# A change to a kernel

A Trainium2 kernel in Tile for eight cores. Each change is traced through the code before it is run; then its result is given, and at the end why.

## The inputs

From the reference program:

~~~python
D_MODEL = 2048
BATCH = 1
SEQ = 512
DEPTH = 2
D_FOURIER = D_MODEL // 4
FOURIER_GROUP = 128
N_FOURIER_GROUPS = D_FOURIER // FOURIER_GROUP
D_DIFF = D_MODEL // 2
DIFF_HEAD_DIM = 128
DIFF_HALF_DIM = DIFF_HEAD_DIM // 2
N_DIFF_HEADS = D_DIFF // DIFF_HEAD_DIM
D_GMLP = D_MODEL - D_FOURIER - D_DIFF
GMLP_GROUP = 128
N_GMLP_GROUPS = D_GMLP // GMLP_GROUP
CHUNK = 128
SPLIT_SIZES = (D_FOURIER, D_FOURIER, D_DIFF, D_DIFF, D_DIFF, D_DIFF, D_GMLP, D_GMLP, D_GMLP)
D_IN = sum(SPLIT_SIZES)
N_BUCKETS = 32
MAX_DISTANCE = 128
Q_BLOCK = 128
EPS = 1e-6
kernel_name = "hybrid_fourier_diffattn_sgu_encoder"
_drawn_inputs = setup_float32
def setup_float32(seed: int = 0) -> dict:
    key = jax.random.key(0)
    ks = jax.random.split(key, 13)
    nrm = jax.random.normal
    x = nrm(ks[0], (BATCH, SEQ, D_MODEL), jnp.float32)
    w_in = nrm(ks[1], (DEPTH, D_MODEL, D_IN), jnp.float32) * D_MODEL ** -0.5
    pre_gain = 1.0 + 0.02 * nrm(ks[2], (DEPTH, D_MODEL), jnp.float32)
    post_gain = 1.0 + 0.02 * nrm(ks[3], (DEPTH, D_MODEL), jnp.float32)
    w_fourier = nrm(ks[4], (DEPTH, D_FOURIER, D_FOURIER), jnp.float32) * D_FOURIER ** -0.5
    lambda_qk = 0.1 * nrm(ks[5], (DEPTH, 4, DIFF_HALF_DIM), jnp.float32)
    diff_out_gain = 1.0 + 0.02 * nrm(ks[6], (DEPTH, D_DIFF), jnp.float32)
    sg_v_gain = 1.0 + 0.02 * nrm(ks[7], (DEPTH, D_GMLP), jnp.float32)
    w_spatial = nrm(ks[8], (DEPTH, N_GMLP_GROUPS, CHUNK, CHUNK), jnp.float32) * CHUNK ** -0.5
    b_spatial = 1.0 + 0.02 * nrm(ks[9], (DEPTH, N_GMLP_GROUPS, CHUNK), jnp.float32)
    w_out = nrm(ks[10], (DEPTH, D_MODEL, D_MODEL), jnp.float32) * D_MODEL ** -0.5
    rel_bias = 0.5 * nrm(ks[11], (N_BUCKETS, N_DIFF_HEADS), jnp.float32)
    return {"x": x, "w_in": w_in, "pre_gain": pre_gain, "post_gain": post_gain,
            "w_fourier": w_fourier, "lambda_qk": lambda_qk, "diff_out_gain": diff_out_gain,
            "sg_v_gain": sg_v_gain, "w_spatial": w_spatial, "b_spatial": b_spatial,
            "w_out": w_out, "rel_bias": rel_bias}
def setup_float32(seed=0):
    import zlib
    import numpy as np
    out = dict(_drawn_inputs(seed))
    spreads = {}
    factors = {}
    for name, (base, spread) in spreads.items():
        noise = np.random.default_rng([zlib.crc32(name.encode()), seed]).standard_normal(out[name].shape)
        drawn = base * np.exp(spread * noise) if base else spread * noise
        out[name] = __import__('jax').numpy.asarray(drawn.astype(out[name].dtype))
    for name, factor in factors.items():
        out[name] = (out[name] * factor).astype(out[name].dtype)
    return out
def setup_inputs():
    return {k: jnp.asarray(v).astype(jnp.bfloat16) for k, v in setup_float32(0).items()}
~~~

## The kernel

This version passes the check below. Parts that the changes do not touch are left out, as marked.

~~~python
import math
import numpy as np
import ml_dtypes
import concourse.bass as bass
from concourse import mybir
BF = mybir.dt.bfloat16
F32 = mybir.dt.float32
ACT = mybir.ActivationFunctionType
ALU = mybir.AluOpType
AX = mybir.AxisListType
GROUPS = [list(range(8))]
EPS = 1e-6
def input_shard_spec():
    return {}
def _consts():
# ... lines 16 to 20 left out
    rel = np.arange(1024) - 511
# ... lines 22 to 26 left out
    kc = np.concatenate([np.eye(128), cs[0], cs[1]], 1).astype(bf)
    oh = onehot[:32].astype(bf)
# ... lines 29 to 34 left out
    dft = np.stack([c, sn]).transpose(2, 0, 1, 3).reshape(128, 4096).astype(bf)
    return kc, oh, dft, selb.reshape(24, 384)
def kernel(tc, ins, outs):
    nc = tc.nc
    kc_np, oh_np, dft_np, selb_np = _consts()
    kc_d = nc.inline_tensor(kc_np, name="kconst")
# ... lines 41 to 44 left out
    gpid = nc.gpsimd.partition_id()
    x = ins["x"]
    w_in, w_out = ins["w_in"], ins["w_out"]
    with (
        tc.sbuf_pool(name="const", bufs=1) as cp,
        tc.sbuf_pool(name="work", bufs=2) as wp,
        tc.psum_pool(name="ps", bufs=1) as pp,
        tc.tile_pool(name="dram", bufs=1, space=bass.MemoryType.DRAM) as dp,
    ):
        def ct(shape, dt, name, tag=None, bufs=1):
            return cp.tile(shape, dt, name=name, tag=tag or name, bufs=bufs)
        def pmm(shape=(128, 512), dt=F32, tag="mm"):
# ... lines 57 to 69 stand in the diff
        for l in range(2):
            share = {"vu1": "wq0", "g21": "wtk0", "bg1": "wk0"}
            W.append({n: ct([128, 16, 256 if n == "tk" else 128], BF, f"w{n}{l}", tag=share.get(f"{n}{l}"))
# ... lines 73 to 80 stand in the diff
        hold = []
        def pace(d, n):
            if len(paced) >= n:
                behind(d, paced[-n])
            while hold:
                behind(d, hold.pop())
            paced.append(d)
# ... lines 88 to 93 left out
        def load_w(l, names):
            w = W[l]
            for n in names:
                if n in ("q", "k", "bg"):
                    load_cols(w[n], l, pid * 128 + {"q": 1024, "k": 2048, "bg": 4096}[n], 128)
                elif n == "tk":
                    v = w_in[l].rearrange("(t p) c -> p t c", p=128)
                    for h in range(2):
                        k = slice(h * 8, h * 8 + 8)
                        pace(nc.sync.dma_start(out=w[n][:, k, 0:128], in_=v[:, k, bass.ds(pid * 128 + 3072, 128)]), 4 - 2 * l)
                        pace(nc.sync.dma_start(out=w[n][:, k, 128:192], in_=v[:, k, bass.ds(pid * 64, 64)]), 4 - 2 * l)
                        pace(nc.sync.dma_start(out=w[n][:, k, 192:256], in_=v[:, k, bass.ds(pid * 64 + 5632, 64)]), 4 - 2 * l)
                elif n == "vu":
                    load_cols(w[n][:, :, 0:64], l, oth * 64 + 5632, 64)
                    load_cols(w[n][:, :, 64:128], l, pid * 64 + 5120, 64)
                else:
                    load_cols(w[n][:, :, 0:64], l, pid * 64 + 512, 64)
                    load_cols(w[n][:, :, 64:128], l, pid * 64 + 6144, 64)
        def load_wo(l):
            o = w_out[l]
            col = bass.ds(pid * 256, 256)
# ... lines 115 to 132 stand in the diff
        stg2 = ct([6, 128], BF, "stg2")
        oh = ct([32, 1024], BF, "oh", tag="fin")
        gq.dma_start(out=oh[:], in_=oh_d[:, :])
        gq.dma_start(out=stg2[0:2, :], in_=ins["pre_gain"][1].rearrange("(k p) -> k p", p=128)[bass.ds(gpid * 2, 2), :])
        gq.dma_start(out=stg2[2:4, :], in_=ins["post_gain"][0].rearrange("(k p) -> k p", p=128)[bass.ds(gpid * 2, 2), :])
        gq.dma_start(out=stg2[4:6, :], in_=ins["diff_out_gain"][:, bass.ds(gpid * 128, 128)])
        wf = ct([128, 2, 4, 64], BF, "wf")
        ws = ct([128, 2, 128], BF, "ws")
        bsr = ct([1, 2, 128], BF, "bsr")
        vgain = ct([128, 2, 64], BF, "vgain")
        pg1 = ct([128, 256], BF, "pg1")
        selb = ct([24, 3, 128], F32, "selb")
        gq.dma_start(out=selb[:], in_=selb_d[:, :].rearrange("p (n c) -> p n c", n=3))
        def small_loads(l):
            gq.dma_start(out=wf[:, l], in_=ins["w_fourier"][l].rearrange("(g p) c -> p g c", p=128)[:, :, bass.ds(gpid * 64, 64)])
            gq.dma_start(out=ws[:, l, :], in_=ins["w_spatial"][l, bass.ds(gpid // 2, 1), :, :].rearrange("a p q -> p (a q)"))
            gq.dma_start(out=bsr[:, l, :], in_=ins["b_spatial"][l, bass.ds(gpid // 2, 1), :])
            gq.dma_start(out=vgain[:, l, :], in_=ins["sg_v_gain"][l, bass.ds(gpid * 64, 64)].partition_broadcast(128))
        ones_bf = ct([128, 128], BF, "ones_bf")
        nc.vector.memset(ones_bf[:], 1.0)
        ones_f = ct([128, 128], F32, "ones_f")
# ... lines 154 to 161 left out
        identf = ct([128, 128], F32, "identf")
        nc.vector.tensor_copy(identf[:], ident)
        pvp = pmm((128, 16), BF)
        nc.tensor.transpose(pvp[:], stg[:], ident[0:16, 0:16])
        pv = ct([128, 22], F32, "pv")
        nc.vector.tensor_copy(pv[:, 0:16], pvp[:])
        def rsq(out, in_, scale):
            nc.scalar.activation(out, in_, ACT.Ln, scale=scale, bias=epst[0:in_.shape[0], :])
            nc.scalar.activation(out, out, ACT.Exp, scale=-0.5)
        rtok = [ct([128, 4], F32, f"rtok{l}") for l in range(2)]
        rbc = [ct([128, 512], F32, f"rbc{l}") for l in range(2)]
        xT = [ct([128, 16, 256], BF, f"xT{s}") for s in range(2)]
        hg = [ct([128, 8, 2, 256], BF, f"hg{s}", tag=f"xT{s}") for s in range(2)]
# ... lines 175 to 219 stand in the diff
            inc = cc.remote_dma_broadcast_einops(dst, src, remote_sem=cc.sems[i], repeat=pat)
            cc.wait_inc(cc.sems[i], inc, acquire=[dst])
        ov = outs[0][0].rearrange("(t p) (r f) -> p t r f", p=128, r=8)
        qT, kT, v, a, vs, vg, vu, gt, uvg, sown, yg, tk = ({} for _ in range(12))
        for l in range(2):
            qT[l] = ct([128, 512], BF, f"qT{l}", tag="qT")
            kT[l] = ct([128, 512], BF, f"kT{l}", tag="kT")
            tk[l] = ct([128, 4, 256], BF, f"tk{l}", tag="tk")
            v[l], a[l], vs[l] = tk[l][:, :, 0:128], tk[l][:, :, 128:192], tk[l][:, :, 192:256]
# ... lines 229 to 234 left out
        def feat(n, l, s, mid=None):
            ps = pmm((128, 256))
            for k in range(16):
                if mid and k in mid:
                    mid[k]()
                nc.tensor.matmul(ps[:], W[l][n][:, k, :], hT(l, k, s), start=(k == 0), stop=(k == 15))
            return ps
        def sl(s):
            return slice(s * 256, (s + 1) * 256)
        def p_k(l, s, mid=None):
            ps = feat("k", l, s, mid)
            nc.vector.tensor_tensor(kT[l][:, sl(s)], ps[:], rbc[l][:, sl(s)], op=ALU.mult)
        def p_q(l, s, mid=None):
            ps = feat("q", l, s, mid)
            nc.vector.scalar_tensor_tensor(qT[l][:, sl(s)], ps[:], 0.125, rbc[l][:, sl(s)], op0=ALU.mult, op1=ALU.mult)
        def p_tok(l, s):
            for t in (2 * s, 2 * s + 1):
                ps = pmm((128, 256))
                o = (t % 2) * 128
                for k in range(16):
                    nc.tensor.matmul(ps[:], hT(l, k, s)[:, o:o + 128], W[l]["tk"][:, k, :], start=(k == 0), stop=(k == 15))
                rt = rtok[l][:, t:t + 1]
                nc.vector.tensor_scalar(tk[l][:, t, :], ps[:], rt, None, op0=ALU.mult)
# ... lines 258 to 262 left out
        X = {}
        def op(name, eng, dur, deps, fn, alloc=(), free=(), lat=None, dma=0.0, boost=0.0):
            assert name not in ops, name
            ops[name] = dict(name=name, eng=eng, dur=dur, deps=list(deps), fn=fn, alloc=list(alloc), free=list(free),
                             lat=0.2 if lat is None else lat, dma=dma, boost=boost)
            return name
        def schedule():
            prio = {}
            users = {n: [] for n in ops}
            for n, o in ops.items():
                for d in o["deps"]:
                    users[d].append(n)
            for n in reversed(list(ops)):
# ... lines 276 to 282 stand in the diff
            out = []
            while left:
                best = {}
                for n, o in left.items():
                    if any(d not in fin for d in o["deps"]):
                        continue
                    t = efree.get(o["eng"], 0.0)
                    for d in o["deps"]:
# ... lines 291 to 294 left out
                    for tag, keys in want.items():
                        for x in range(len(keys)):
                            at = len(live[tag]) + x - SLOTS[tag]
# ... lines 298 to 327 left out
        def psn(key, tag="mm", shape=(128, 256), dt=F32):
            X[key] = pmm(shape, dt, tag)
            return X[key]
        NM = 0.1315
        def feat_ops(n, l, s, deps):
            key = f"{n}{l}{s}"
            for h in range(2):
                def fn(h=h):
                    if h == 0:
# ... lines 337 to 351 stand in the diff
                key = f"tok{l}{t}"
                for h in range(2):
                    def fn(h=h, key=key, o=(t % 2) * 128):
                        if h == 0:
# ... lines 356 to 369 stand in the diff
                nc.scalar.activation(X["sqo" + L][:], vu[l][0:64, sl(s)], ACT.Square)
            op("sqo" + L, "ACT", .31, ["vuev" + L], sqo_)
            def jv_():
                for t in (2 * s, 2 * s + 1):
                    jv = wp.tile([128, 64], BF, name="jv")
                    nc.vector.scalar_tensor_tensor(jv[:], vs[l][:, t, :], 1.0, vs[l][:, t, :], op0=ALU.mult, op1=ALU.mult, accum_out=sown[l][:, t:t + 1])
            op("jv" + L, "DVE", .28, tkd, jv_)
# ... lines 377 to 384 left out
            def vg_():
                for t in (2 * s, 2 * s + 1):
                    nc.vector.scalar_tensor_tensor(vg[l][:, t, :], vs[l][:, t, :], sown[l][:, t:t + 1], vgain[:, l, :], op0=ALU.mult, op1=ALU.mult)
            op("vg" + L, "DVE", .4, ["vrs" + L] + tkd, vg_)
        def gate_ops(l, s, h):
            L = f"{l}{s}{h}"
            n = ("g2", "bg")[h]
            g = gt[l][:, s, h, :]
            key = feat_ops(n, l, s, [f"hg{s}", f"ssp{s}"] if l else [])
            def ev():
# ... lines 395 to 401 stand in the diff
                nc.scalar.activation(xc[:], xc[:], ACT.Exp, scale=-1.0)
                nc.scalar.activation(xc[:], xc[:], ACT.Ln, bias=1.0)
                nc.scalar.activation(X["sg" + L][:], xc[:], ACT.Exp, scale=-1.0)
            op("gex" + L, "ACT", 1.2, ["gev" + L], ex, alloc=[("sg", "sg" + L)], free=["xc" + L])
            def g2_():
                nc.vector.tensor_tensor(g, g, X["sg" + L][:], op=ALU.mult)
                if h == 0:
                    nc.vector.tensor_tensor(g[64:128, :], g[64:128, :], vu[l][64:128, sl(s)], op=ALU.mult)
            op("gg" + L, "DVE", .53 if h == 0 else .2, ["gex" + L] + ([f"vuev{l}{s}"] if h == 0 else []), g2_, free=["sg" + L])
        def attn_ops(l, i):
            s, u = i // 2, i % 2
            L = f"{l}{i}"
            qs = slice(i * 128, (i + 1) * 128)
            def qk_():
                for c in range(2):
# ... lines 417 to 423 stand in the diff
                    if c == 0:
# ... lines 425 to 431 stand in the diff
                    (nl, nm), (p, sm) = X["nl" + L], X["p" + L]
                    nc.scalar.activation(p[:, c, :], nl[:, c, :], ACT.Exp, bias=nm[:, c:c + 1], scale=-1.0, accum_out=sm[:, c:c + 1])
                op(f"ex{L}{c}", "ACT", .71, [f"ttr{L}{c}"] + ([f"ex{L}0"] if c else []), ex, alloc=[] if c else [("p", "p" + L)], free=["nl" + L] if c else [])
            def dg_():
                sm = X["p" + L][1]
                nc.vector.reciprocal(sm[:], sm[:])
# ... lines 438 to 444 stand in the diff
                for kb in range(4):
                    for c in range(2):
                        nc.tensor.matmul(w[:, kb, :], p[:, c, kb * 128:(kb + 1) * 128], dg[:, c, :], start=(c == 0), stop=(c == 1))
            op("wt" + L, "PE", .53, ["dg" + L], wt_, alloc=[("lg", "wt" + L)], free=["p" + L, "dg" + L])
            def wts_():
                X["wts" + L] = wp.tile([128, 4, 128], BF, name="wts")
                nc.scalar.copy(X["wts" + L][:], X["wt" + L][:])
            op("wts" + L, "ACT", .48, ["wt" + L], wts_, alloc=[("wts", "wts" + L)], free=["wt" + L])
            def pv_():
                if u == 0:
# ... lines 455 to 461 stand in the diff
            def yac_():
                p = psn("yac" + L)
                for r in range(8):
                    nc.tensor.matmul(p[0:64, :], pq[l][:, r, :], uvg[l][:, r, sl(s)], start=(r == 0), stop=(r == 7))
                for u in range(2):
# ... lines 467 to 473 stand in the diff
            op("yacv" + L, "DVE", .34, ["yacp" + L, f"gg{L}0"], yacv, free=["yac" + L])
            pvs = [f"pv{l}{2 * s + u}" for u in range(2)]
            def sqb_():
                X["sqb" + L] = wp.tile([128, 256], BF, name="sqb")
                nc.scalar.activation(X["sqb" + L][:], X["o" + L][:], ACT.Square)
            op("sqb" + L, "ACT", .27, pvs, sqb_, free=["o" + L])
            def so_():
                nc.tensor.matmul(psn("bso" + L)[:], ones_bf[:], X["sqb" + L][:], start=True, stop=True)
            op("bso" + L, "PE", .14, ["sqb" + L], so_, alloc=[("mm", "bso" + L)])
# ... lines 483 to 489 stand in the diff
            op("ro" + L, "ACT", .82, ["bso" + L], ro_, free=["bso" + L])
            def yb_():
                X["ybt" + L] = wp.tile([128, 256], BF, name="yb")
                INS["yb", l, s] = nc.vector.tensor_tensor(X["ybt" + L][:], X["og" + L][:], X["ro" + L][:], op=ALU.mult)
            op("ybv" + L, "DVE", .34, ["og" + L, "ro" + L], yb_)
        def out_ops(l, s):
            L = f"{l}{s}"
            tag = "lg" if (l, s) == (1, 1) else "z"
            for h in range(2):
                for j in range(2):
                    def fn(h=h, j=j):
                        js = slice(j * 128, (j + 1) * 128)
                        if h == 0:
                            psn(f"z{L}{j}", tag)
                        for r in range(8):
# ... lines 505 to 511 stand in the diff
            x1s = lambda j: x1[:, j, sl(s)]
            def alloc_():
                if ("sq", s) not in X:
                    X["sq", s] = wp.tile([128, 2, 2, 256], BF, name="sqz", tag="sqz", bufs=2)
                return X["sq", s]
            for j in range(2):
                op(f"zsq{s}{j}", "ACT", .27, [f"out{L}1{j}"], lambda j=j: nc.scalar.activation(alloc_()[:, 0, j, :], X[f"z{L}{j}"][:], ACT.Square))
                op(f"zx{s}{j}", "DVE", .34, [f"out{L}1{j}", "resid"], lambda j=j: nc.vector.tensor_tensor(alloc_()[:, 1, j, :], X[f"z{L}{j}"][:], x1s(j), op=ALU.mult))
            def b_():
# ... lines 521 to 527 stand in the diff
            op(f"s1{s}", "DVE", .33, [f"stp{s}"], s1_, free=[f"stp{s}"])
        def chain2_ops(s):
            L = f"0{s}"
            def c1():
                nc.tensor.matmul(psn(f"rzp{s}")[:], selb[:, 0, :], ST[s][:], start=True, stop=True)
            op(f"rzp{s}", "PE", .6, [f"st{s}"], c1, alloc=[("mm", f"rzp{s}")])
            def rz_():
                X["rz", s] = wp.tile([128, 256], F32, name="rz_")
# ... lines 536 to 571 left out
            op(f"rtok{s}", "DVE", .07, [f"rtp{s}"], lambda: nc.vector.tensor_copy(rtok[1][:, 2 * s:2 * s + 2], X[f"rtp{s}"][:]), free=[f"rtp{s}"])
            for j in range(2):
                def tr(j=j):
                    p = psn(f"xt{s}{j}")
                    for u in range(2):
                        t = 2 * s + u
                        nc.tensor.transpose(p[:, u * 128:(u + 1) * 128], x1[:, j, t * 128:(t + 1) * 128], identf[:])
                op(f"xt{s}{j}", "PE", .27, [f"x1{s}"], tr, alloc=[("mm", f"xt{s}{j}")])
                op(f"x1t{s}{j}", "DVE", .34, [f"xt{s}{j}", "x1tfree"], lambda j=j: nc.vector.tensor_copy(
                    x1t[:, 2 * s:2 * s + 2, j * 128:(j + 1) * 128], X[f"xt{s}{j}"][:].rearrange("p (t f) -> p t f", t=2)), free=[f"xt{s}{j}"])
        SZ = [wp.tile([128, 2], F32, name=f"sz{s}", bufs=1) for s in range(2)]
        RZT = [wp.tile([128, 2], F32, name=f"rzt{s}", bufs=1) for s in range(2)]
        fin = [ct([128, 2, 256], BF, f"fin{s}") for s in range(2)]
# ... lines 585 to 590 left out
        def fin_ops(s, us, dep):
            n = us.stop - us.start
            r = RZT[s][:, us]
            key = f"{s}{us.start}"
# ... lines 595 to 605 left out
        def opened(name, outs_, stream, after):
            def fn():
# ... lines 608 to 610 left out
        def closed(name, after):
            return op("close" + name, "Pool", .05, after, lambda: CC["cm"].__exit__(None, None, None), lat=0.0)
        def send(name, dep, opening, i, dst, src, dma, pat="R p f -> S p R f", wait=0.7):
            return op(name, "Pool", .05, [dep, opening], lambda: bc(CC["cc"], i, dst(), src(), pat), dma=dma, lat=wait)
        uv = {}
        def uv_ops(l, last):
            def d_():
                p = psn(f"uv{l}", shape=(128, 512))
# ... lines 619 to 625 stand in the diff
            op(f"uvc{l}", "DVE", .6, [f"dft{l}"], c_, free=[f"uv{l}"])
            o = opened(f"u{l}", lambda: [uvg[l][:]], "u", last)
            send(f"u{l}", f"uvc{l}", o, 0, lambda: uvg[l][:], lambda: uv[l][:], 2.91)
            return [closed(f"u{l}", [f"u{l}"])]
        def ycoll_ops(l, s, last):
            o = opened(f"y{l}{s}", lambda: [yg[l][s][h][:] for h in range(2)], s, last)
            send(f"yac{l}{s}", f"yacv{l}{s}", o, 0, lambda: yg[l][s][0][:], lambda: X[f"yact{l}{s}"][:], 1.46)
            send(f"yb{l}{s}", f"ybv{l}{s}", o, 1, lambda: yg[l][s][1][:], lambda: X[f"ybt{l}{s}"][:], 1.46)
            return [closed(f"y{l}{s}", [f"yac{l}{s}", f"yb{l}{s}"])]
        def ccoll_ops(s, last):
            hgv = lambda: hg[s][:].rearrange("p r j f -> p r (j f)")
            def outs_():
                ST[s] = wp.tile([24, 256], F32, name="st")
                return [ST[s][:], hgv()]
            o = opened(f"c{s}", outs_, s, last)
            send(f"st{s}", f"s1{s}", o, 0, lambda: ST[s][:], lambda: X["s1", s][:], .07, pat="R p f -> S (R p) f", wait=.5)
            chain2_ops(s)
            send(f"hg{s}", f"xg{s}", o, 1, hgv, lambda: X["xg", s][:].rearrange("p j f -> p (j f)"), 2.91)
# ... lines 644 to 723 stand in the diff
                    if i == 0:
                        hold.append(INS[hold_])
                    load_wo(1) if n == "wo" else load_w(1, [n])
                    if i == len(l_) - 1:
                        while hold:
                            hold.pop()
                op("ld" + n, "SP", 0.0, deps if i == 0 else [f"ld{l_[i - 1]}"], fn, dma=4.4 if n in ("tk", "wo") else 2.9, lat=0.0)
        last = uv_ops(0, [])
        for s in range(2):
            q_ops(0, s)
            vu_ops(0, s)
            gate_ops(0, s, 0)
            gate_ops(0, s, 1)
# ... lines 737 to 748 stand in the diff
        chain_ops(0)
        last = ccoll_ops(0, last)
        loads(["s10"], ("s1", 0), ["vu"])
        loads(["xg0"], ("xg", 0), ["g2"])
        last = ycoll_ops(0, 1, last)
        loads(["ybv01"], ("yb", 0, 1), ["bg", "wo"])
# ... lines 755 to 801 left out
~~~

## The check

Each version is built for the chip and then run in the instruction-level simulator with its race detector on. The run must end, and the outputs must be finite and agree with the reference within bounds. A version can fail by a data race, a semaphore race, a deadlock, NaN or inf, wrong values, a read of memory that it has not written, or a refusal by the build. The simulator fills memory that was never written with NaN and refuses most reads of bytes that still belong to an earlier tile. Tile gives a tile its slot at its first write; tiles of one tag take their slots in the order in which the code first writes them, while other ready work may be reordered; a deadlock over slots is found when the kernel is built.

## Change 1, to the kernel above

~~~diff
--- before.py
+++ after.py
@@ -57,13 +57,13 @@
             return pp.tile(list(shape), dt, name="p" + tag, tag=tag, bufs={"mm": 3, "lg": 2, "z": 2}[tag])
         kc = ct([128, 384], BF, "kc")
         stg = ct([16, 128], BF, "stg")
+        nc.scalar.dma_start(out=kc[:], in_=kc_d[:, :])
         nc.scalar.dma_start(out=stg[:], in_=ins["pre_gain"][0].rearrange("(k p) -> k p", p=128))
-        nc.scalar.dma_start(out=kc[:], in_=kc_d[:, :])
         nc.scalar.preload_act_table_set("natural_log_exp_and_others")
         ident = kc[:, 0:128]
         xt = ct([128, 4, 2048], BF, "xt", tag="big")
         xv = x[0].rearrange("(t p) d -> p t d", p=128)
-        for t in range(2):
+        for t in range(4):
             nc.sync.dma_start(out=xt[:, t, :], in_=xv[:, t, :])
         pid = nc.sync.partition_id()
         W, Wo = [], []
@@ -73,8 +73,6 @@
                       for n in ("k", "tk", "q", "vu", "g2", "bg")})
             Wo.append(ct([128, 2, 8, 256], BF, f"wo{l}"))
         dft = ct([128, 2, 4, 512], BF, "dft")
-        def load_x(t):
-            pace(nc.sync.dma_start(out=xt[:, t, :], in_=xv[:, t, :]), 4)
         paced = []
         def behind(d, other):
             tc.add_manual_dep(d.ins, other.ins.name, mybir.DependencyInfo(mybir.DependencyClass.Sync, mybir.DependencyReason.DATA), reason="pace")
@@ -115,18 +113,16 @@
             pace(nc.sync.dma_start(out=Wo[l][0:64, 0, :, :], in_=o[0:512, :].rearrange("(r p) c -> p r c", p=64)[:, :, col]), 4 - 2 * l)
             pace(nc.sync.dma_start(out=Wo[l][64:128, 0, :, :], in_=o[1536:2048, :].rearrange("(r p) c -> p r c", p=64)[:, :, col]), 4 - 2 * l)
             pace(nc.sync.dma_start(out=Wo[l][:, 1, :, :], in_=o[512:1536, :].rearrange("(r p) c -> p r c", p=128)[:, :, col]), 4 - 2 * l)
-        load_w(0, ["k"])
-        load_x(2)
-        load_x(3)
         lqk = ct([128, 2, 4, 64], BF, "lqk")
         xown = ct([128, 4, 256], BF, "xown", tag="x1t")
-        load_w(0, ["tk", "q"])
-        nc.sync.dma_start(out=lqk[:], in_=ins["lambda_qk"][:, :, :].partition_broadcast(128))
+        load_w(0, ["k", "tk", "q"])
         nc.sync.dma_start(out=xown[:], in_=xv[:, :, bass.ds(pid * 256, 256)])
         for h in range(2):
             pace(nc.sync.dma_start(out=dft[:, h], in_=dft_d[:, h * 2048:h * 2048 + 2048].rearrange("p (t s) -> p t s", t=4)), 4)
         load_w(0, ["vu", "g2", "bg"])
         load_wo(0)
+        load_w(1, ["k"])
+        nc.scalar.dma_start(out=lqk[:], in_=ins["lambda_qk"][:, :, :].partition_broadcast(128))
         relb = ct([32, 1], BF, "relb")
         gq = nc.gpsimd
         gq.dma_start(out=relb[:], in_=ins["rel_bias"][:, bass.ds(gpid, 1)])
@@ -175,45 +171,30 @@
         def hT(l, k, s):
             return xT[s][:, k, :] if l == 0 else hg[s][:, k // 2, k % 2, :]
         ss0 = ct([128, 4], F32, "ss0")
-        def sumsq(t):
-            if t % 2 == 0:
-                sq = W[1]["k"]
-                nc.scalar.activation(sq[:].rearrange("p k c -> p (k c)"), xt[:, t, :], ACT.Square, accum_out=ss0[:, t:t + 1])
+        def sumsq(t, e):
+            sq = W[1]["k" if e is nc.scalar else "tk"][:].rearrange("p k c -> p (k c)")[:, 0:2048]
+            if e is nc.scalar:
+                e.activation(sq, xt[:, t, :], ACT.Square, accum_out=ss0[:, t:t + 1])
             else:
-                sq = W[1]["q"]
-                nc.vector.scalar_tensor_tensor(sq[:].rearrange("p k c -> p (k c)"), xt[:, t, :], 1.0, xt[:, t, :], op0=ALU.mult, op1=ALU.mult, accum_out=ss0[:, t:t + 1])
+                e.scalar_tensor_tensor(sq, xt[:, t, :], 1.0, xt[:, t, :], op0=ALU.mult, op1=ALU.mult, accum_out=ss0[:, t:t + 1])
         def prep_x(s):
+            xp = []
             for b in range(4):
                 ps = pmm((128, 4, 256), BF, tag="z" if b < 2 else "lg")
                 for u in range(2):
                     for d in range(4):
                         dd = b * 4 + d
                         nc.tensor.transpose(ps[:, d, u * 128:(u + 1) * 128], xt[:, 2 * s + u, dd * 128:(dd + 1) * 128], ident)
-                XP[s, b] = ps
-            sumsq(2 * s)
+                xp.append(ps)
             for b in range(4):
                 for d in range(4):
                     dd = b * 4 + d
                     if b % 2 == 0:
-                        nc.vector.tensor_scalar(xT[s][:, dd, :], XP[s, b][:, d, :], pv[:, dd:dd + 1], None, op0=ALU.mult)
+                        nc.vector.tensor_scalar(xT[s][:, dd, :], xp[b][:, d, :], pv[:, dd:dd + 1], None, op0=ALU.mult)
                     else:
-                        nc.scalar.activation(xT[s][:, dd, :], XP[s, b][:, d, :], ACT.Copy, scale=pv[:, dd:dd + 1])
-            if s == 0:
-                nc.vector.tensor_copy(relbb[:], relb[:].to_broadcast([32, 128]))
-            sumsq(2 * s + 1)
-            ts = slice(2 * s, 2 * s + 2)
-            rsq(rtok[0][:, ts], ss0[:, ts], 1.0 / 2048)
-        XP = {}
+                        nc.scalar.activation(xT[s][:, dd, :], xp[b][:, d, :], ACT.Copy, scale=pv[:, dd:dd + 1])
         relbb = ct([32, 128], BF, "relbb")
         xss = ct([128, 512], F32, "xss")
-        def prep_r(s):
-            rp = pmm((128, 256))
-            for u in range(2):
-                dgx = wp.tile([128, 128], F32, name="dgx")
-                nc.vector.tensor_scalar(dgx[:], identf[:], ss0[:, 2 * s + u:2 * s + u + 1], None, op0=ALU.mult)
-                nc.tensor.matmul(rp[:, u * 128:(u + 1) * 128], ones_f[:], dgx[:], start=True, stop=True)
-            rsq(rbc[0][:, s * 256:(s + 1) * 256], rp[:], 1.0 / 2048)
-            nc.vector.tensor_copy(xss[:, s * 256:(s + 1) * 256], rp[:])
         def coll(stream, outs_):
             return tc.collective(replica_groups=GROUPS, shared_outs=outs_, sems=len(outs_), stream=stream)
         def bc(cc, i, dst, src, pat="R p f -> S p R f"):
@@ -276,7 +257,7 @@
                 o = ops[n]
                 tail_ = max((prio[u] for u in users[n]), default=0.0)
                 prio[n] = o["dur"] + o["lat"] + o["dma"] + o["boost"] + tail_
-            fin, start, efree, dma_free = {}, {}, {}, 0.0
+            fin, start, efree, dma_free = {}, {}, {"PE": 10.5, "DVE": 11.5, "ACT": 14.0, "Pool": 15.0}, 36.0
             live = {t: [] for t in SLOTS}
             freed = {}
             left = dict(ops)
@@ -337,15 +318,15 @@
                         psn(key)
                     for k in range(8 * h, 8 * h + 8):
                         nc.tensor.matmul(X[key][:], W[l][n][:, k, :], hT(l, k, s), start=(k == 0), stop=(k == 15))
-                op(f"{key}.{h}", "PE", 8 * NM, deps + ([f"ld{n}"] if l and n != "k" else []) if h == 0 else [f"{key}.0"], fn, alloc=[("mm", key)] if h == 0 else [])
+                op(f"{key}.{h}", "PE", 8 * NM, deps + ([f"ld{n}"] if l and n != "k" else [] if l else [f"ld0{n}"]) if h == 0 else [f"{key}.0"], fn, alloc=[("mm", key)] if h == 0 else [])
             return key
         def q_ops(l, s):
             key = feat_ops("q", l, s, [f"hg{s}", f"ssp{s}"] if l else [])
-            op(f"qev{l}{s}", "DVE", .34, [key + ".1"] + ([f"rbc{s}"] if l else []), lambda: nc.vector.scalar_tensor_tensor(
+            op(f"qev{l}{s}", "DVE", .34, [key + ".1"] + [f"rbc{s}" if l else f"rb0{s}"], lambda: nc.vector.scalar_tensor_tensor(
                 qT[l][:, sl(s)], X[key][:], 0.125, rbc[l][:, sl(s)], op0=ALU.mult, op1=ALU.mult), free=[key])
         def k_ops(l, s):
-            key = feat_ops("k", l, s, [f"hg{s}", f"ssp{s}"])
-            op(f"kev{l}{s}", "DVE", .34, [key + ".1", f"rbc{s}"], lambda: nc.vector.tensor_tensor(
+            key = feat_ops("k", l, s, [f"hg{s}", f"ssp{s}"] if l else [])
+            op(f"kev{l}{s}", "DVE", .34, [key + ".1", f"rbc{s}" if l else f"rb0{s}"], lambda: nc.vector.tensor_tensor(
                 kT[l][:, sl(s)], X[key][:], rbc[l][:, sl(s)], op=ALU.mult), free=[key])
         def tok_ops(l, s):
             for t in (2 * s, 2 * s + 1):
@@ -356,14 +337,14 @@
                             psn(key)
                         for k in range(8 * h, 8 * h + 8):
                             nc.tensor.matmul(X[key][:], hT(l, k, s)[:, o:o + 128], W[l]["tk"][:, k, :], start=(k == 0), stop=(k == 15))
-                    op(f"{key}.{h}", "PE", 8 * NM, [f"hg{s}", f"rtp{s}", "ldtk"] if h == 0 else [f"{key}.0"], fn, alloc=[("mm", key)] if h == 0 else [])
-                op(f"tkev{l}{t}", "DVE", .4, [key + ".1", f"rtok{s}"], lambda t=t, key=key: nc.vector.tensor_scalar(
+                    op(f"{key}.{h}", "PE", 8 * NM, ([f"hg{s}", f"rtp{s}", "ldtk"] if l else ["ld0tk"]) if h == 0 else [f"{key}.0"], fn, alloc=[("mm", key)] if h == 0 else [])
+                op(f"tkev{l}{t}", "DVE", .4, [key + ".1", f"rtok{s}" if l else f"rt0{s}"], lambda t=t, key=key: nc.vector.tensor_scalar(
                     tk[l][:, t, :], X[key][:], rtok[l][:, t:t + 1], None, op0=ALU.mult), free=[key])
         def vu_ops(l, s):
             L = f"{l}{s}"
-            tkd = [f"tkev{l}{t}" for t in (2 * s, 2 * s + 1)] if l else []
+            tkd = [f"tkev{l}{t}" for t in (2 * s, 2 * s + 1)]
             key = feat_ops("vu", l, s, [f"hg{s}", f"ssp{s}"] if l else [])
-            op("vuev" + L, "DVE", .34, [key + ".1"] + ([f"rbc{s}"] if l else []), lambda: nc.vector.tensor_tensor(
+            op("vuev" + L, "DVE", .34, [key + ".1"] + [f"rbc{s}" if l else f"rb0{s}"], lambda: nc.vector.tensor_tensor(
                 vu[l][:, sl(s)], X[key][:], rbc[l][:, sl(s)], op=ALU.mult), free=[key])
             def sqo_():
                 X["sqo" + L] = wp.tile([64, 256], BF, name="sqo")
@@ -395,7 +376,7 @@
                 nc.vector.tensor_tensor(g, X[key][:], rbc[l][:, sl(s)], op=ALU.mult)
                 X["xc" + L] = wp.tile([128, 256], F32, name="xc", tag="f5", bufs=3)
                 nc.vector.tensor_scalar(X["xc" + L][:], g, -40.0, None, op0=ALU.max)
-            op("gev" + L, "DVE", .67, [key + ".1"] + ([f"rbc{s}"] if l else []), ev, free=[key], alloc=[("xc", "xc" + L)])
+            op("gev" + L, "DVE", .67, [key + ".1"] + [f"rbc{s}" if l else f"rb0{s}"], ev, free=[key], alloc=[("xc", "xc" + L)])
             def ex():
                 xc = X["xc" + L]
                 X["sg" + L] = wp.tile([128, 256], BF, name="sg", bufs=3)
@@ -417,7 +398,7 @@
                     cs = slice(64 * c, 64 * c + 64)
                     lg = psn(f"lg{L}{c}", "lg", (128, 512))
                     nc.tensor.matmul(lg[:], qT[l][cs, qs], kT[l][cs, :], start=True, stop=True)
-            kd = [f"kev{l}{t}" for t in range(2)] if l else []
+            kd = [f"kev{l}{t}" for t in range(2)]
             op("qk" + L, "PE", .37, [f"qev{l}{s}"] + kd, qk_, alloc=[("lg", f"lg{L}0"), ("lg", f"lg{L}1")])
             for c in range(2):
                 def ttr(c=c):
@@ -425,7 +406,7 @@
                         X["nl" + L] = wp.tile([128, 2, 512], F32, name="nl"), wp.tile([128, 2], F32, name="nm")
                     nl, nm = X["nl" + L]
                     nc.vector.tensor_tensor_reduce(nl[:, c, :], X[f"lg{L}{c}"][:], tb[:, 384 - 128 * i:896 - 128 * i], -1.0, 3e38, ALU.add, ALU.min, nm[:, c:c + 1])
-                op(f"ttr{L}{c}", "DVE", .61, ["qk" + L] + ([f"ttr{L}0"] if c else []), ttr, free=[f"lg{L}{c}"], alloc=[] if c else [("nl", "nl" + L)])
+                op(f"ttr{L}{c}", "DVE", .61, ["qk" + L, "tbl"] + ([f"ttr{L}0"] if c else []), ttr, free=[f"lg{L}{c}"], alloc=[] if c else [("nl", "nl" + L)])
                 def ex(c=c):
                     if c == 0:
                         X["p" + L] = wp.tile([128, 2, 512], BF, name="p"), wp.tile([128, 2], F32, name="sm")
@@ -438,7 +419,7 @@
                 dg = X["dg" + L] = wp.tile([128, 2, 128], BF, name="dg")
                 nc.vector.tensor_scalar(dg[:, 0, :], ident, sm[:, 0:1], None, op0=ALU.mult)
                 nc.vector.tensor_scalar(dg[:, 1, :], ident, sm[:, 1:2], neglam[:, l:l + 1], op0=ALU.mult, op1=ALU.mult)
-            op("dg" + L, "DVE", .6, [f"ex{L}1"], dg_, alloc=[("dg", "dg" + L)])
+            op("dg" + L, "DVE", .6, [f"ex{L}1", "lam"], dg_, alloc=[("dg", "dg" + L)])
             def wt_():
                 p, dg = X["p" + L][0], X["dg" + L]
                 w = psn("wt" + L, "lg", (128, 4, 128))
@@ -455,7 +436,7 @@
                     X[f"o{l}{s}"] = pp.tile([128, 256], F32, name="po", tag="o", bufs=1)
                 for kb in range(4):
                     nc.tensor.matmul(X[f"o{l}{s}"][:, u * 128:(u + 1) * 128], v[l][:, kb, :], X["wts" + L][:, kb, :], start=(kb == 0), stop=(kb == 3))
-            op("pv" + L, "PE", .27, ["wts" + L] + ([f"tkev{l}{t}" for t in range(4)] if l else []) + ([f"pv{l}{i - 1}"] if u else []), pv_,
+            op("pv" + L, "PE", .27, ["wts" + L] + [f"tkev{l}{t}" for t in range(4)] + ([f"pv{l}{i - 1}"] if u else []), pv_,
                alloc=[] if u else [("o", f"o{l}{s}")], free=["wts" + L])
         def y_ops(l, s):
             L = f"{l}{s}"
@@ -467,7 +448,7 @@
                     ts = slice(u * 128, (u + 1) * 128)
                     nc.tensor.matmul(p[64:128, ts], vg[l][:, 2 * s + u, :], wsT[l][:], start=True, stop=False)
                     nc.tensor.matmul(p[64:128, ts], ones_bf[0:1, 0:64], bsr[:, l, :], start=False, stop=True)
-            op("yacp" + L, "PE", 1.75, ["vg" + L, f"gev{L}0", f"u{l}"] + (["small1"] if l else []), yac_, alloc=[("mm", "yac" + L)])
+            op("yacp" + L, "PE", 1.75, ["vg" + L, f"gev{L}0", f"u{l}", f"small{l}"], yac_, alloc=[("mm", "yac" + L)])
             def yacv():
                 X["yact" + L] = wp.tile([128, 256], BF, name="yac")
                 INS["yac", l, s] = nc.vector.tensor_tensor(X["yact" + L][:], X["yac" + L][:], gt[l][:, s, 0, :], op=ALU.mult)
@@ -483,7 +464,7 @@
             def og_():
                 X["og" + L] = wp.tile([128, 256], F32, name="og")
                 nc.vector.scalar_tensor_tensor(X["og" + L][:], X["o" + L][:], gl[:, l:l + 1], gt[l][:, s, 1, :], op0=ALU.mult, op1=ALU.mult)
-            op("og" + L, "DVE", .4, pvs + [f"gg{L}1"], og_, free=["o" + L])
+            op("og" + L, "DVE", .4, pvs + [f"gg{L}1", "lam"], og_, free=["o" + L])
             def ro_():
                 X["ro" + L] = wp.tile([128, 256], F32, name="ro")
                 rsq(X["ro" + L][:], X["bso" + L][:], 1.0 / 128)
@@ -505,7 +486,7 @@
                             y, w = yg[l][s][h][:, r, :], Wo[l][:, h, r, :]
                             nc.tensor.matmul(X[f"z{L}{j}"][:], w[:, js] if l == 0 else y[:, js], y if l == 0 else w,
                                              start=(h == 0 and r == 0), stop=(h == 1 and r == 7))
-                    op(f"out{L}{h}{j}", "PE", 8 * NM, [("yac", "yb")[h] + L] + (["ldwo"] if l else []) + ([f"out{L}0{j}"] if h else []), fn,
+                    op(f"out{L}{h}{j}", "PE", 8 * NM, [("yac", "yb")[h] + L] + ["ldwo" if l else "ld0wo"] + ([f"out{L}0{j}"] if h else []), fn,
                        alloc=[] if h else [(tag, f"z{L}{j}")])
         def chain_ops(s):
             L = f"0{s}"
@@ -521,7 +502,7 @@
                 p = psn(f"stp{s}", shape=(3, 256))
                 for n in range(4):
                     nc.tensor.matmul(p[:], sel[:, n % 2, n // 2, :], X["sq", s][:, n // 2, n % 2, :], start=(n == 0), stop=(n == 3))
-            op(f"stp{s}", "PE", .54, [f"zsq{s}0", f"zsq{s}1", f"zx{s}0", f"zx{s}1"], b_, alloc=[("mm", f"stp{s}")])
+            op(f"stp{s}", "PE", .54, [f"zsq{s}0", f"zsq{s}1", f"zx{s}0", f"zx{s}1", "pv2"], b_, alloc=[("mm", f"stp{s}")])
             def s1_():
                 X["s1", s] = wp.tile([3, 256], F32, name="s1")
                 INS["s1", s] = nc.vector.tensor_copy(X["s1", s][:], X[f"stp{s}"][:])
@@ -619,7 +600,7 @@
                 for h in range(2):
                     for t in range(4):
                         nc.tensor.matmul(p[64 * h:64 * h + 64, :], a[l][:, t, :], dft[:, h, t, :], start=(t == 0), stop=(t == 3))
-            op(f"dft{l}", "PE", 1.8 if l == 0 else 1.2, [f"tkev{l}{t}" for t in range(4)] if l else [], d_, alloc=[("mm", f"uv{l}")])
+            op(f"dft{l}", "PE", 1.8 if l == 0 else 1.2, [f"tkev{l}{t}" for t in range(4)] + ([] if l else ["ld0dft"]), d_, alloc=[("mm", f"uv{l}")])
             def c_():
                 uv[l] = ct([128, 512], BF, f"uv{l}", tag="uv")
                 nc.vector.tensor_copy(uv[l][:], X[f"uv{l}"][:])
@@ -644,80 +625,126 @@
             return [closed(f"c{s}", [f"st{s}", f"hg{s}"])]
         ST, INS = {}, {}
         prep = []
+        SQE = nc.gpsimd
+        ARRIVE = dict(k=11.5, tk=16.0, q=19.0, xown=20.0, dft=23.3, vu=26.3, g2=29.3, bg=32.3, wo=36.0, ws=17.0, lqk=17.0)
+        SSQ = [8.0, 12.5]
         done = order("PE", "DVE", "Activation", "Pool")
+        sumsq(0, nc.scalar)
+        prep_x(0)
+        nc.vector.tensor_copy(relbb[:], relb[:].to_broadcast([32, 128]))
+        sumsq(1, SQE)
+        prep_x(1)
+        sumsq(2, nc.scalar)
+        sumsq(3, SQE)
         small_loads(0)
-        prep_x(0)
-        k0 = feat("k", 0, 0)
+        for n, t in ARRIVE.items():
+            op("ld0" + n, "in " + n, t, [], lambda: None, lat=0.0)
         drow = ct([128, 1024], BF, "drow", tag="rz")
-        ps = [pmm() for h in range(2)]
-        for h in range(2):
-            nc.tensor.matmul(ps[h][:], relbb[:], oh[:, h * 512:(h + 1) * 512], start=True, stop=True)
-        nc.vector.tensor_copy(drow[:, 0:512], ps[0][:])
-        nc.scalar.copy(drow[:, 512:1024], ps[1][:])
-        prep_r(0)
-        nc.vector.tensor_tensor(kT[0][:, sl(0)], k0[:], rbc[0][:, sl(0)], op=ALU.mult)
-        prep_x(1)
         dscr = dp.tile([128, 1024], BF, name="dscr")
-        nc.scalar.dma_start(out=dscr[:], in_=drow[:])
         tb = ct([128, 896], BF, "tb")
-        dap = dscr[:]
-        gq.dma_start(out=tb[:], in_=bass.AP(dap.tensor, dap.offset + 127, [[1023, 128], [1, 896]]))
-        small_loads(1)
-        gq.dma_start(out=pg1[:], in_=ins["post_gain"][1, bass.ds(gpid * 256, 256)].partition_broadcast(128))
-        k1 = feat("k", 0, 1)
-        prep_r(1)
-        nc.vector.tensor_tensor(kT[0][:, sl(1)], k1[:], rbc[0][:, sl(1)], op=ALU.mult)
-        p_tok(0, 0)
-        load_w(1, ["k"])
-        pvp = pmm((128, 6), BF)
-        nc.tensor.transpose(pvp[:], stg2[:], ident[0:6, 0:6])
-        nc.vector.tensor_copy(pv[:, 16:22], pvp[:])
+        def rel_():
+            for h in range(2):
+                nc.tensor.matmul(psn(f"rel{h}", shape=(128, 512))[:], relbb[:], oh[:, h * 512:(h + 1) * 512], start=True, stop=True)
+        def tb_():
+            dap = dscr[:]
+            gq.dma_start(out=tb[:], in_=bass.AP(dap.tensor, dap.offset + 127, [[1023, 128], [1, 896]]))
+            small_loads(1)
+            gq.dma_start(out=pg1[:], in_=ins["post_gain"][1, bass.ds(gpid * 256, 256)].partition_broadcast(128))
+        op("rel", "PE", .5, [], rel_, alloc=[("mm", "rel0"), ("mm", "rel1")])
+        op("drow0", "DVE", .6, ["rel"], lambda: nc.vector.tensor_copy(drow[:, 0:512], X["rel0"][:]), free=["rel0"])
+        def drow_():
+            nc.scalar.copy(drow[:, 512:1024], X["rel1"][:])
+            nc.scalar.dma_start(out=dscr[:], in_=drow[:])
+        op("drow1", "ACT", .55, ["rel", "drow0"], drow_, free=["rel1"])
+        op("tbl", "Pool", 5.0, ["drow1"], tb_, lat=4.0)
+        def norm_ops(s):
+            ts = slice(2 * s, 2 * s + 2)
+            op(f"ss{s}", "in ss", SSQ[s], [], lambda: None, lat=0.0)
+            op(f"rt0{s}", "ACT", .43, [f"ss{s}"], lambda: rsq(rtok[0][:, ts], ss0[:, ts], 1.0 / 2048))
+            dg2 = []
+            def dgx_():
+                for u in range(2):
+                    dg2.append(wp.tile([128, 128], F32, name="dgx", tag="dgx", bufs=2))
+                    nc.vector.tensor_scalar(dg2[u][:], identf[:], ss0[:, 2 * s + u:2 * s + u + 1], None, op0=ALU.mult)
+            op(f"dgx{s}", "DVE", .4, [f"ss{s}"], dgx_)
+            def rp_():
+                p = psn(f"rp{s}")
+                for u in range(2):
+                    nc.tensor.matmul(p[:, u * 128:(u + 1) * 128], ones_f[:], dg2[u][:], start=True, stop=True)
+            op(f"rp{s}", "PE", .52, [f"dgx{s}"], rp_, alloc=[("mm", f"rp{s}")])
+            op(f"rb0{s}", "ACT", .82, [f"rp{s}"], lambda: rsq(rbc[0][:, sl(s)], X[f"rp{s}"][:], 1.0 / 2048), free=[f"rp{s}"])
+            op(f"xss{s}", "DVE", .33, [f"rp{s}"], lambda: nc.vector.tensor_copy(xss[:, sl(s)], X[f"rp{s}"][:]), free=[f"rp{s}"])
         sel = ct([128, 2, 2, 3], BF, "sel")
-        nc.vector.memset(sel[:], 0.0)
-        nc.vector.memset(sel[:, :, 0, 0:1], 1.0)
-        for j in range(2):
-            g = pv[:, 18 + j:19 + j]
-            nc.vector.tensor_copy(sel[:, j, 1, 1:2], g)
-            nc.vector.tensor_tensor(sel[:, j, 0, 2:3], g, g, op=ALU.mult)
-        wsT, pq = [], []
-        def small(l):
-            ps = pmm((128, 128), BF)
-            nc.tensor.transpose(ps[:], ws[:, l, :], ident)
-            t_ = ct([128, 128], BF, f"wsT{l}")
-            nc.vector.tensor_copy(t_[:], ps[:])
-            wsT.append(t_)
-            pqt = ct([128, 8, 64], BF, f"pq{l}")
-            ps = pmm((128, 8, 64))
-            for r in range(8):
-                nc.tensor.matmul(ps[:, r, :], kc[:, 128 + 128 * (r % 2):256 + 128 * (r % 2)], wf[:, l, r // 2, :], start=True, stop=True)
-            nc.scalar.activation(pqt[:], ps[:], ACT.Copy, scale=1.0 / 256)
-            pq.append(pqt)
-        small(0)
+        op("pv2p", "PE", .12, [], lambda: nc.tensor.transpose(psn("pv2", shape=(128, 6), dt=BF)[:], stg2[:], ident[0:6, 0:6]), alloc=[("mm", "pv2")])
+        def pv2_():
+            nc.vector.tensor_copy(pv[:, 16:22], X["pv2"][:])
+            nc.vector.memset(sel[:], 0.0)
+            nc.vector.memset(sel[:, :, 0, 0:1], 1.0)
+            for j in range(2):
+                g = pv[:, 18 + j:19 + j]
+                nc.vector.tensor_copy(sel[:, j, 1, 1:2], g)
+                nc.vector.tensor_tensor(sel[:, j, 0, 2:3], g, g, op=ALU.mult)
+        op("pv2", "DVE", .5, ["pv2p"], pv2_, free=["pv2"])
+        wsT, pq = {}, {}
+        def small_ops(l):
+            def a_():
+                nc.tensor.transpose(psn(f"sma{l}", shape=(128, 128), dt=BF)[:], ws[:, l, :], ident)
+            op(f"sma{l}", "PE", .12, ["ld0ws"], a_, alloc=[("mm", f"sma{l}")])
+            def at():
+                wsT[l] = ct([128, 128], BF, f"wsT{l}")
+                nc.vector.tensor_copy(wsT[l][:], X[f"sma{l}"][:])
+            op(f"wsT{l}", "DVE", .13, [f"sma{l}"], at, free=[f"sma{l}"])
+            def b_():
+                p = psn(f"smb{l}", shape=(128, 8, 64))
+                for r in range(8):
+                    nc.tensor.matmul(p[:, r, :], kc[:, 128 + 128 * (r % 2):256 + 128 * (r % 2)], wf[:, l, r // 2, :], start=True, stop=True)
+            op(f"smb{l}", "PE", .28, ["ld0ws"], b_, alloc=[("mm", f"smb{l}")])
+            def bt():
+                pq[l] = ct([128, 8, 64], BF, f"pq{l}")
+                nc.scalar.activation(pq[l][:], X[f"smb{l}"][:], ACT.Copy, scale=1.0 / 256)
+            op(f"small{l}", "ACT", .48, [f"smb{l}", f"wsT{l}"], bt, free=[f"smb{l}"])
         x1 = ct([128, 2, 512], F32, "x1")
         xg0 = ct([128, 2, 512], BF, "xg0")
         x1t = ct([128, 4, 256], F32, "x1t", tag="x1t")
-        for j in range(2):
-            ps = pmm((128, 512), BF)
-            for t in range(4):
-                nc.tensor.transpose(ps[:, t * 128:(t + 1) * 128], xown[:, t, j * 128:(j + 1) * 128], ident)
-            nc.vector.tensor_copy(x1[:, j, :], ps[:])
-            nc.vector.tensor_scalar(xg0[:, j, :], ps[:], pv[:, 16 + j:17 + j], None, op0=ALU.mult)
+        def resid_ops():
+            for j in range(2):
+                def tr(j=j):
+                    p = psn(f"xo{j}", shape=(128, 512), dt=BF)
+                    for t in range(4):
+                        nc.tensor.transpose(p[:, t * 128:(t + 1) * 128], xown[:, t, j * 128:(j + 1) * 128], ident)
+                op(f"xo{j}", "PE", .3, ["ld0xown"], tr, alloc=[("mm", f"xo{j}")])
+                op(f"x1c{j}", "DVE", .6, [f"xo{j}"], lambda j=j: nc.vector.tensor_copy(x1[:, j, :], X[f"xo{j}"][:]))
+                op(f"xgc{j}", "DVE", .4, [f"x1c{j}", "pv2"], lambda j=j: nc.vector.tensor_scalar(xg0[:, j, :], X[f"xo{j}"][:], pv[:, 16 + j:17 + j], None, op0=ALU.mult), free=[f"xo{j}"])
+            op("resid", "DVE", 0.0, ["xgc0", "xgc1", "lam"], lambda: None, lat=0.0)
+            op("x1tfree", "DVE", 0.0, ["resid"], lambda: None, lat=0.0)
         lprod = ct([128, 2, 2, 64], F32, "lprod")
-        nc.vector.tensor_tensor(lprod[:], lqk[:, :, 0:4:2, :], lqk[:, :, 1:4:2, :], op=ALU.mult)
         lsum = ct([128, 2, 2], F32, "lsum")
-        nc.vector.reduce_sum(lsum[:], lprod[:], axis=AX.X)
         lexp = ct([128, 2, 2], F32, "lexp")
-        nc.scalar.activation(lexp[:], lsum[:], ACT.Exp)
         neglam = ct([128, 2], F32, "neglam")
-        nc.vector.tensor_tensor(neglam[:], lexp[:, :, 1], lexp[:, :, 0], op=ALU.subtract)
         gl = ct([128, 2], F32, "gl")
-        for l in range(2):
-            li = 0.8 - 0.6 * math.exp(-0.3 * l)
-            nc.vector.tensor_scalar(neglam[:, l:l + 1], neglam[:, l:l + 1], -li, None, op0=ALU.add)
-            nc.vector.tensor_scalar(gl[:, l:l + 1], pv[:, 20 + l:21 + l], 1.0 - li, None, op0=ALU.mult)
         pgg = ct([128, 2], F32, "pgg")
-        nc.vector.tensor_tensor(pgg[:], pv[:, 16:18], pv[:, 18:20], op=ALU.mult)
-        p_tok(0, 1)
+        def lam_ops():
+            def a_():
+                nc.vector.tensor_tensor(lprod[:], lqk[:, :, 0:4:2, :], lqk[:, :, 1:4:2, :], op=ALU.mult)
+                nc.vector.reduce_sum(lsum[:], lprod[:], axis=AX.X)
+            op("lsum", "DVE", .8, ["ld0lqk"], a_)
+            op("lexp", "ACT", .1, ["lsum"], lambda: nc.scalar.activation(lexp[:], lsum[:], ACT.Exp))
+            def b_():
+                nc.vector.tensor_tensor(neglam[:], lexp[:, :, 1], lexp[:, :, 0], op=ALU.subtract)
+                for l in range(2):
+                    li = 0.8 - 0.6 * math.exp(-0.3 * l)
+                    nc.vector.tensor_scalar(neglam[:, l:l + 1], neglam[:, l:l + 1], -li, None, op0=ALU.add)
+                    nc.vector.tensor_scalar(gl[:, l:l + 1], pv[:, 20 + l:21 + l], 1.0 - li, None, op0=ALU.mult)
+                nc.vector.tensor_tensor(pgg[:], pv[:, 16:18], pv[:, 18:20], op=ALU.mult)
+            op("lam", "DVE", .6, ["lexp", "pv2"], b_)
+        for s in range(2):
+            norm_ops(s)
+            k_ops(0, s)
+        for s in range(2):
+            tok_ops(0, s)
+        small_ops(0)
+        lam_ops()
+        resid_ops()
         def loads(deps, hold_, l_):
             for i, n in enumerate(l_):
                 def fn(i=i, n=n):
@@ -737,12 +764,7 @@
             attn_ops(0, 2 * s)
             attn_ops(0, 2 * s + 1)
             y_ops(0, s)
-        op("resid", "DVE", 0.0, [], lambda: None)
-        op("x1tfree", "DVE", 0.0, ["resid"], lambda: None)
-        def sm1():
-            small(1)
-        op("small1", "PE", .4, [], sm1, alloc=[("mm", "sma"), ("mm", "smb")])
-        op("small1f", "DVE", .2, ["small1"], lambda: None, free=["sma", "smb"])
+        small_ops(1)
         last = ycoll_ops(0, 0, last)
         loads(["ybv00"], ("yb", 0, 0), ["tk", "q"])
         out_ops(0, 0)
~~~

### Trace

1. The hunks in order.
 - Hunk 1: `kc` is loaded before `stg` on the ACT queue; all four `xt` slices are loaded on SP by a plain loop.
 - Hunk 2: `load_x` goes.
 - Hunk 3: the SP load order becomes `load_w(0, ["k", "tk", "q"])`, `xown`, `dft`, `vu`/`g2`/`bg`, `load_wo(0)`, `load_w(1, ["k"])`; `lqk` moves to the ACT queue.
 - Hunk 4: `sumsq(t, e)` uses `W[1]["k"]` or `W[1]["tk"]` as its discarded output; `prep_x` loses its sums and `prep_r` goes.
 - Hunk 5: engine start times enter the model scheduler.
 - Hunks 6 to 16: layer 0 gets dependency names (`ld0*`, `rb0*`, `rt0*`, `tbl`, `lam`, `small{l}`, `pv2`).
 - Hunk 17: the inline prologue becomes ops (`rel`, `drow*`, `tbl`, `norm_ops`, `pv2`, `small_ops`, `resid_ops`, `lam_ops`), with two sums of squares on Pool; the old `load_w(1, ["k"])` after `p_tok(0, 0)` is deleted.
 - Hunk 18: `small_ops(1)` replaces `sm1`.

2. Hunk 1: does `ident` still follow its load? `ident = kc[:, 0:128]` reads the tile that `kc_d` writes, and Tile derives the wait from the access. The swap of the two DMAs changes only time. The four `xt` writes touch disjoint slices `xt[:, t, :]`, t = 0..3. Closed.

3. Hunk 2: does anything still call `load_x`? Both calls, `load_x(2)` and `load_x(3)`, are deleted in hunk 3. `paced` and `behind` remain. Closed.

4. Hunk 3, pacing: could SP wait on compute that waits on SP? `behind(d, paced[-n])` names only earlier paced DMAs, and `hold` is empty in the prologue. The layer 0 tiles and `wk1` are the first tiles of their tags: `share` puts only `vu1`, `g21` and `bg1` on older tags. So every SP load up to `load_w(1, ["k"])` can finish without compute. No cycle here.

5. Hunk 3, the content of `W[1]["k"]`: who writes it, and in which code order? `load_w(1, ["k"])` stands as a plain statement of the kernel body, after `load_wo(0)`; it calls `load_cols(w[n], l, pid * 128 + 2048, 128)` with l = 1, filling `W[1]["k"]` with w_in columns. The `load_cols` body is left out; its first argument is the destination tile.

6. Hunk 4, the other writer: `sq = W[1]["k" if e is nc.scalar else "tk"][:].rearrange("p k c -> p (k c)")[:, 0:2048]`. For "k" the tile is [128, 16, 128], so 16 × 128 = 2048 elements and the slice covers all of it. The call `e.activation(sq, xt[:, t, :], ACT.Square, accum_out=ss0[:, t:t + 1])` writes x² over all of `W[1]["k"]`. This happens in `sumsq(0, nc.scalar)` and `sumsq(2, nc.scalar)`, both after `done = order(...)`, hence after the load of step 5 in code order.

7. Is that overwrite repaired by a later load? The deleted line `load_w(1, ["k"])` used to sit after `prep_x(1)`, where all `sumsq` calls were done. The remaining `loads` calls name `["vu"]`, `["g2"]`, `["bg", "wo"]` and `["tk", "q"]`; none names "k". `feat_ops` confirms the intent: `[f"ld{n}"] if l and n != "k" else []`, so layer 1's k has no load op to wait for. The tail of the kernel after the `["bg", "wo"]` loads is left out, but an `ldk` there would not be a dependency of the k matmuls.

8. What does the machine then do? Tile keeps write-after-write order by code order, so ACT waits for the `wk1` DMA, then Square writes x² of t = 0, later of t = 2. No race: the order is enforced, in the wrong direction. Layer 1's `W[l][n][:, k, :]` in `feat_ops("k", 1, s)` reads x² of token slice 2. Since x is normal, these are numbers near 1, where true weights have spread 2048^-0.5 ≈ 0.022.

9. Size of the error: each k element is a sum over 2048 normalised features times x² with root mean square √3, so about √(2048·3) ≈ 78 instead of about 1. Logits grow about as much, and the softmax becomes nearly one-hot on wrong keys. `ttr` takes the row extreme and `ex` uses it as bias, so exponents stay at or below zero and the sum is at least one: finite. Eight heads, half of the model width, feed layer 1's output projection with wrong attention.

10. Is the same hazard present for `W[1]["tk"]`? Pool's `sumsq(1)` and `sumsq(3)` write its first 2048 of 4096 elements, and `loads(["ybv00"], ("yb", 0, 0), ["tk", "q"])` fills it afterwards. `tok_ops` waits on "ldtk". This one closes.

11. Pool as the engine for `scalar_tensor_tensor` with `accum_out`: operands `xt`, `sq` and `ss0` are all SBUF, so the Trainium skill's ban of GpSimd from PSUM is not met. Whether Pool accepts this form with an accumulator the Trainium skill does not say; it stays a possible refusal.

12. PSUM in `prep_x`: four tiles of 4 × 256 bf16 = 2048 bytes, one bank each, two of "z" and two of "lg"; `prep_x(1)` reuses them after the evacuations. The total is 3 + 2 + 2 + 1 = 8 banks. Closed.

13. Hunk 17, `small_ops(1)`: does `sma1` read `ws[:, 1, :]` before it is written? The write is `small_loads(1)` inside `tb_`, while `sma1` depends only on "ld0ws". In the model, "ld0ws" ends at 17.0; `rel` can start at 10.5, `drow1` near 14.0 and `tbl` near 15.0. If the emission follows model start times, `tbl` precedes `sma1`. The emission lines are left out, so this is a risk, not a finding.

14. Other moved reads: `tb` is guarded by "tbl" in `ttr`; `neglam` and `gl` by "lam"; `pq` and `wsT` by "small{l}", which itself depends on `wsT{l}`; `sel` by "pv2"; `xg0` and `x1` by "resid". `xo{j}` is freed by `xgc{j}`, which follows `x1c{j}`. `dg2` is filled by `dgx{s}` before `rp{s}`. These close.

15. Weighing: the certain fault is `load_w(1, ["k"])` placed ahead of `sumsq(0, nc.scalar)` and `sumsq(2, nc.scalar)`, which erase layer 1's k weights on every schedule without any race or unwritten byte. The Pool form of step 11 and the order of step 13 are only possible faults. The forecast is a run that ends with finite outputs that miss the reference through layer 1's attention.

Verdict before the run: it gives wrong values (chance of passing: 4 in 100).

### Result

The version was refused by the build.

~~~text
ValueError: I-299: Engine Pool is invalid for TensorScalarPtr instruction. Must be DVE. A scalar_tensor_tensor runs only on the Vector engine (DVE), and the compiler refuses the program. Use nc.vector.scalar_tensor_tensor
~~~

## Why change 1 failed

Another version passed the same check. Against the failing version (the hunks that bear on the fault; 3 others are left out):

~~~diff
--- before.py
+++ after.py
@@ -121,7 +121,6 @@
             pace(nc.sync.dma_start(out=dft[:, h], in_=dft_d[:, h * 2048:h * 2048 + 2048].rearrange("p (t s) -> p t s", t=4)), 4)
         load_w(0, ["vu", "g2", "bg"])
         load_wo(0)
-        load_w(1, ["k"])
         nc.scalar.dma_start(out=lqk[:], in_=ins["lambda_qk"][:, :, :].partition_broadcast(128))
         relb = ct([32, 1], BF, "relb")
         gq = nc.gpsimd
@@ -625,9 +624,9 @@
             return [closed(f"c{s}", [f"st{s}", f"hg{s}"])]
         ST, INS = {}, {}
         prep = []
-        SQE = nc.gpsimd
+        SQE = nc.vector
         ARRIVE = dict(k=11.5, tk=16.0, q=19.0, xown=20.0, dft=23.3, vu=26.3, g2=29.3, bg=32.3, wo=36.0, ws=17.0, lqk=17.0)
-        SSQ = [8.0, 12.5]
+        SSQ = [10.0, 14.0]
         done = order("PE", "DVE", "Activation", "Pool")
         sumsq(0, nc.scalar)
         prep_x(0)
@@ -636,6 +635,7 @@
         prep_x(1)
         sumsq(2, nc.scalar)
         sumsq(3, SQE)
+        load_w(1, ["k"])
         small_loads(0)
         for n, t in ARRIVE.items():
             op("ld0" + n, "in " + n, t, [], lambda: None, lat=0.0)
~~~

The change sets `SQE = nc.gpsimd` and calls `sumsq(1, SQE)` and `sumsq(3, SQE)`. Inside `sumsq`, any engine that is not `nc.scalar` takes the else arm, `e.scalar_tensor_tensor(sq, xt[:, t, :], 1.0, xt[:, t, :], op0=ALU.mult, op1=ALU.mult, accum_out=ss0[:, t:t + 1])`. The operation is therefore issued on Pool. The message gives the deciding rule: a TensorScalarPtr instruction on Pool is invalid and "Must be DVE", because "A scalar_tensor_tensor runs only on the Vector engine (DVE)". The rule comes from the message.

The message does not say which call was met first; `sumsq(1, SQE)` is likely, as the first in code order.

The repair's `SQE = nc.vector` sends both calls to the Vector engine and cures this fault. The unchanged kernel wrote the same operation as `nc.vector.scalar_tensor_tensor` for odd `t`, so it never met the rule.

The repair also moves `load_w(1, ["k"])` from after `load_wo(0)` to after `sumsq(3, SQE)`. That removes a second fault which the build hid: Square output written over layer 1's k weights after their load. Its result in the failing version is not run.

On a chip. The build refuses this version, so no program exists and nothing reaches a chip.

The trace in hindsight. Step 11 reached the deciding call and let it go as "a possible refusal". It tested only whether the operands were in PSUM, found SBUF, and left the legality of the instruction on Pool unsettled. `SQE = nc.gpsimd` and the else arm of `sumsq` fix the engine and operation in print, and the deleted line spelled it `nc.vector.scalar_tensor_tensor`. What the print does not contain is the builder's rule; a reader who knows it needs nothing more.

Step 15 ranked a wrong-value fault as certain above this one, although a refusal by the build comes before any run. The fault of steps 5 to 9 is supported by code order, and the repair moves that load; the passing version does not have it.

Step 12's total of 8 banks is right: the "o" bank, which has no entry in `pmm`, comes from `pv_`, which calls `pp.tile` directly.

Step 1 miscounted the hunks. The printed diff has 19: the dependency names of layer 0 run through hunk 17 (`dft{l}`), the prologue is hunk 18 and the call `small_ops(1)` is hunk 19. Its labels "Hunk 17" and "Hunk 18", and the "Hunk 17" of step 13, are therefore too low; the slip did not affect the verdict.

To carry over. When a change lets a variable choose the engine, check for each value it takes whether that engine accepts the exact operation, apart from where the operands lie; `scalar_tensor_tensor` is accepted only on the Vector engine. Rank a doubt of that kind ahead of wrong values, since the build refuses before anything runs.
